# Transformer forward pass with sliding-window, pooling, differential and stick-breaking mixing

A Trainium2 kernel in raw Bass, and a series of changes to it. Each change is traced through the code, then its result is given.

The sync engine streams weight pairs into the two halves of `raw`. Weights and activations are held as high and low parts (`WH`/`WL`, `XH`/`XL`, `MH`/`ML`), and the PE sums three products per tile in `U`, whose results are counted by `psum_done` and `result_taken`. Attention scores are formed in `Z`, transposes pass through `PP` and head outputs collect in `O`, with the scalar and vector engines doing exponentials, masks, scans and normalisation through `ea`, `cc`, `tb` and `sq`. GPSIMD builds the masks and sums squares for the norms, and the feed-forward part runs as a `Fori` loop over blocks. Ordering between engines is by explicit semaphore counts, and `after` makes an engine wait for its own last instruction.

## The inputs

The reference program's inputs, by name, type and shape:

~~~text
x: float32 [1, 512, 1024]
norm_g: float32 [2, 1024]
attn_w_in: float32 [1, 1024, 2560]
attn_sinks: float32 [1, 16]
attn_w_out: float32 [1, 1024, 1024]
pool_w_in: float32 [1, 1024, 2048]
pool_w_mix: float32 [1, 4, 256, 256]
pool_scale: float32 [1, 1024]
pool_w_out: float32 [1, 1024, 1024]
final_g: float32 [1024]
w_in_2: float32 [2, 1024, 3072]
w_o_2: float32 [2, 1024, 1024]
attn_norm_2: float32 [2, 1024]
subln_norm_2: float32 [2, 128]
lam_q1_2: float32 [2, 64]
lam_k1_2: float32 [2, 64]
lam_q2_2: float32 [2, 64]
lam_k2_2: float32 [2, 64]
mlp_norm_2: float32 [2, 1024]
w_ff1_2: float32 [2, 1024, 4096]
w_ff2_2: float32 [2, 4096, 1024]
final_norm_2: float32 [1024]
~~~

## The kernel

This version passes the check below. Parts that the changes do not touch are left out, as marked.

~~~python
import math
from contextlib import ExitStack
import concourse.bass as bass
from concourse import mybir
F32 = mybir.dt.float32
F32R = mybir.dt.float32r
BF16 = mybir.dt.bfloat16
ALU = mybir.AluOpType
ACT = mybir.ActivationFunctionType
P = 128
EPS = 1e-6
NEG = -1e30
class Tally:
    def __init__(self):
        self.n = {}
    def take(self, name, k=1):
        before = self.n.get(name, 0)
        self.n[name] = before + k
        return before
def make_plan(depth):
    tally = Tally()
    def slot(kind, j, results, **more):
        return dict(kind=kind, j=j, t=tally.take("t"), r=tally.take("r", results), n=results, steps=[], **more)
# ... lines 24 to 89 left out
def build(nc, x, norm_g, attn_w_in, attn_sinks, attn_w_out, pool_w_in, pool_w_mix, pool_scale,
          pool_w_out, final_g, w_in_2, w_o_2, attn_norm_2, subln_norm_2, lam_q1_2, lam_k1_2,
          lam_q2_2, lam_k2_2, mlp_norm_2, w_ff1_2, w_ff2_2, final_norm_2, rope_table, out):
    S, D = x.shape[1], x.shape[2]
    KT = D // P
    NB = S // P
    DEPTH = w_in_2.shape[0]
    FF = w_ff1_2.shape[2]
    BLOCKS = FF // D
    plan = make_plan(DEPTH)
    LAST_T = plan["tiles"]
    NS = S + NB
    POOL_W = (2, 4, 8, 16)
    PAD = max(POOL_W)
    ZOFF = {3: 0, 2: 512, 0: 896, 1: 1024}
    CHUNKS = [(0, 512, [3]), (512, 512, [2, 0]), (1024, 256, [1])]
    G_NORM, G_FINAL, G_SCALE, G_ATTN, G_MLP, G_LAST, G_SUB = 0, 16, 24, 32, 48, 64, 72
    GROWS = G_SUB + DEPTH
    with ExitStack() as ctx:
        def sb(name, shape, dt=F32, c=ctx):
            return c.enter_context(nc.sbuf_tensor(name, shape, dt))
        def sem(name):
            return ctx.enter_context(nc.semaphore(name))
        xT = sb("xT", [P, KT, S])
        XH, XL = sb("XH", [P, KT, S], F32R), sb("XL", [P, KT, S], F32R)
        MH, ML = sb("MH", [P, KT, S], F32R), sb("ML", [P, KT, S], F32R)
        raw = sb("raw", [P, 2, KT * 256])
        WH, WL = sb("WH", [P, 4, KT * P], F32R), sb("WL", [P, 4, KT * P], F32R)
# ... lines 118 to 138 left out
        U = ctx.enter_context(nc.psum_tensor("U", [P, 2, 512], F32))
        Z = ctx.enter_context(nc.psum_tensor("Z", [P, 1536], F32))
        PP = ctx.enter_context(nc.psum_tensor("PP", [P, 2, 512], F32))
        O = ctx.enter_context(nc.psum_tensor("O", [P, 512], F32))
# ... lines 143 to 157 left out
        keys, queries, values = (sb(n, [P, 4, S], c=a2) for n in ("keys", "queries", "values"))
        qk = {"dfk": keys, "dfq": queries, "dfv": values, "sbk": keys, "sbq": queries, "sbv": values}
        cs = sb("cs", [P, 2, S], c=a2)
        ea = sb("ea", [P, 3, 1280], c=a2)
# ... lines 162 to 167 left out
        a3.close()
        in_landed, par_landed = sem("in_landed"), sem("par_landed")
        raw_landed = [sem("raw_landed0"), sem("raw_landed1")]
        hi_done, lo_done = sem("hi_done"), sem("lo_done")
        cs_landed, rope_shifted, rope_done = sem("cs_landed"), sem("rope_shifted"), sem("rope_done")
        psum_done, result_taken = sem("psum_done"), sem("result_taken")
        const_ready, const_f = sem("const_ready"), sem("const_f")
        gain_done, gain_ready = sem("gain_done"), sem("gain_ready")
        lam_dot, lam_exp = sem("lam_dot"), sem("lam_exp")
        xh_ready, xg_ready = sem("xh_ready"), sem("xg_ready")
        xt_ready = sem("xt_ready")
        sq_ready, acc_done = sem("sq_ready"), sem("acc_done")
        stat_y, sub_v, sub_y, dfw_ready = sem("stat_y"), sem("sub_v"), sem("sub_y"), sem("dfw_ready")
        z_done, z_free = sem("z_done"), sem("z_free")
        p0_done, p0_free = sem("p0_done"), sem("p0_free")
        p1_done, p1_free = sem("p1_done"), sem("p1_free")
        o_done, o_free = sem("o_done"), sem("o_free")
        negm_ready, exp_done, p_ready = sem("negm_ready"), sem("exp_done"), sem("p_ready")
        gate_e, gate_o = sem("gate_e"), sem("gate_o")
        mh_ready, m_ready = sem("mh_ready"), sem("m_ready")
        sbl_ready, sbd_ready, w_ready = sem("sbl_ready"), sem("sbd_ready"), sem("w_ready")
        ss_ready, od_ready, f_hi = sem("ss_ready"), sem("od_ready"), sem("f_hi")
        u_sq = sem("u_sq")
        dve_step, act_step = sem("dve_step"), sem("act_step")
        stored = sem("stored")
        freed, wo_tiles = {}, set()
        for name, part in plan.items():
            if name in ("attn", "pool") or name[0] == "layer":
                for s in part:
                    freed[s["t"]] = s["r"] + s["n"] * (2 if s["kind"][-1] == "v" and s["t"] % 2 == 0 else 1)
                    if s["kind"] == "wo":
                        wo_tiles.add(s["t"])
            elif name[0] == "ff":
                for i in range(16 * BLOCKS):
                    freed[part[0] + i] = part[1] + i + 1
        all_steps = [st for n, part in plan.items() if n in ("attn", "pool") or n[0] == "layer" for s in part for st in s["steps"]]
        all_stats = [st for st in all_steps if st["op"] == "stat"] + [p for n, p in plan.items() if "stat" in n or "stat" in n[0]]
        all_stats.sort(key=lambda st: st["zd"])
        swa_t_of = {st["h"]: st for st in all_steps if st["op"] == "swa_t"}
        def raw_view(t):
            k = 4 if t in wo_tiles else 8
            n = 4 * 256 // k
            return raw[:, t // 2 % 2, :].rearrange("p (k n) -> p k n", k=k)[:, :, n * (t % 2):n * (t % 2) + n], k
        def w_slot(w, t, k):
            return w[:, t % 4, :].rearrange("p (k n) -> p k n", k=k)
        def rev(ap, z0, z1):
            return ap[:, z0:z1][:, ::-1]
        def rows(w, c0, n=256):
            return w[:, c0:c0 + n].rearrange("(k p) n -> p k n", p=P)
        def pair_sources():
            w = attn_w_in[0]
            cols = [1024, 1280] + [256 * i for i in range(4)] + [1536 + 256 * i for i in range(4)]
            out_ = [rows(w, c) for c in cols]
            out_ += [rows(attn_w_out[0], 256 * i) for i in range(4)]
            out_ += [rows(pool_w_in[0], 256 * i) for i in range(8)]
            out_ += [pool_w_mix[0].rearrange("g (k p) n -> p (g k) n", p=P)]
            out_ += [rows(pool_w_out[0], 256 * i) for i in range(4)]
            layers = []
            for l in range(DEPTH):
                w = w_in_2[l]
                dfq, sbq, third = 1536, 0, 512
                pairs = []
                for base in (dfq, sbq):
                    for half in range(2):
                        pairs += [rows(w, base + a * third + 256 * half) for a in (1, 0, 2)]
                for r0 in (512, 0):
                    pairs += [w_o_2[l][r0:r0 + 512, c:c + 512].rearrange("(k p) n -> p k n", p=P) for c in (0, 512)]
                layers.append(pairs)
            return out_, layers
        block = ctx.enter_context(nc.Block())
        @block.sync
        def _(sp):
            for s in range(NB):
                sp.dma_start(xin[:, s, :], x[0, s * P:(s + 1) * P, :]).then_inc(in_landed, 16)
            pairs, layers = pair_sources()
            def load(p, src, phase, parity):
                if phase is not None:
                    sp.wait_ge(lo_done, phase)
                k = src.shape[1]
                dst = raw[:, parity, :].rearrange("p (k n) -> p k n", k=k)
                sp.dma_start(dst, src).then_inc(raw_landed[parity], 16)
            p = 0
            for src in pairs[:2]:
                load(p, src, None, p % 2)
                p += 1
            params = [(grow[G_NORM:G_NORM + 16, :], norm_g.rearrange("l (k p) -> (l k) p", p=P)),
                      (grow[G_FINAL:G_FINAL + 8, :], final_g.rearrange("(k p) -> k p", p=P)),
                      (grow[G_SCALE:G_SCALE + 8, :], pool_scale.rearrange("l (k p) -> (l k) p", p=P)),
                      (grow[G_ATTN:G_ATTN + 16, :], attn_norm_2.rearrange("l (k p) -> (l k) p", p=P)),
                      (grow[G_MLP:G_MLP + 16, :], mlp_norm_2.rearrange("l (k p) -> (l k) p", p=P)),
                      (grow[G_LAST:G_LAST + 8, :], final_norm_2.rearrange("(k p) -> k p", p=P)),
                      (grow[G_SUB:G_SUB + DEPTH, :], subln_norm_2)]
            for dst, src in params:
                sp.dma_start(dst, src).then_inc(par_landed, 16)
            sp.dma_start(sink[:], attn_sinks[0].partition_broadcast(P)).then_inc(par_landed, 16)
            for i, v in enumerate((lam_q1_2, lam_k1_2, lam_q2_2, lam_k2_2)):
                sp.dma_start(lamv[:, i, :], v.rearrange("l d -> (l d)").partition_broadcast(P)).then_inc(par_landed, 16)
            for src in pairs[2:]:
                load(p, src, 2 * p - 2, p % 2)
                p += 1
            for l in range(DEPTH):
                for src in layers[l]:
                    load(p, src, 2 * p - 2, p % 2)
                    p += 1
                with sp.Fori(0, BLOCKS) as b:
                    for i in range(8):
                        if i < 4:
                            src = w_ff1_2[l][:, bass.ds(b * D + 256 * i, 256)].rearrange("(k p) n -> p k n", p=P)
                        else:
                            c = 256 * (i - 4)
                            src = w_ff2_2[l][bass.ds(b * D, D), c:c + 256].rearrange("(k p) n -> p k n", p=P)
                        load(None, src, b * 16 + (2 * (p + i) - 2), (p + i) % 2)
                p += 8 * BLOCKS
            for s in range(NB):
                sp.wait_ge(result_taken, plan["last_r"] + 2 * s + 2)
                sp.dma_start(out[0, s * P:(s + 1) * P, :], yrow[:, s, :]).then_inc(stored, 16)
            sp.wait_ge(stored, 16 * NB)
        @block.gpsimd
        def _(pool):
            g = nc.gpsimd
            g.memset(ident[:], 0.0)
            g.memset(identb[:], 0.0)
            g.memset(ones[:], 1.0)
            g.memset(mean_w[:], 1.0 / D)
            g.memset(mask_sw[:], 0.0)
            g.memset(mask_sb[:], 0.0)
            g.memset(mask_df[:], 0.0)
            for s in range(PAD):
                last = g.memset(inv_n[:, s:s + 1], 1.0 / (s + 1))
            last.then_inc(const_f, 1)
            pool.wait_ge(const_f, 1)
            g.memset(mask_df[0:64, 448:512], NEG)
            for m in (ident, identb):
                g.affine_select(out=m[:], in_=m[:], compare_op=ALU.not_equal, fill=1.0, base=0,
                                pattern=[[-1, P]], channel_multiplier=1)
            g.affine_select(out=mask_sw[:, 0:P], in_=mask_sw[:, 0:P], compare_op=ALU.is_gt, fill=NEG,
                            base=0, pattern=[[1, P]], channel_multiplier=-1)
            g.affine_select(out=mask_sw[:, P:256], in_=mask_sw[:, P:256], compare_op=ALU.is_ge, fill=NEG,
                            base=0, pattern=[[-1, P]], channel_multiplier=1)
            g.affine_select(out=mask_sb[:], in_=mask_sb[:], compare_op=ALU.is_gt, fill=NEG,
                            base=0, pattern=[[-1, P]], channel_multiplier=1).then_inc(const_ready, 1)
            for s in range(4 + 2 * DEPTH):
                if s:
                    pool.wait_ge(z_done, all_stats[s - 1]["zd"] + 1)
                if s in (3, 5):
                    before = plan["pool"][-1]["r"] + 1 if s == 3 else plan["ff", 0][1]
                    pool.wait_ge(result_taken, before)
                    pool.dma_start(cs[:], rope_table).then_inc(cs_landed, 16)
                for kt in range(KT):
                    n = KT * s + kt
                    pool.wait_ge(sq_ready, n + 1)
                    if kt == 0:
                        g.tensor_copy(acc[:], sq[:, n % 2, :]).then_inc(acc_done, 1)
                    else:
                        pool.wait_ge(acc_done, n)
                        g.tensor_tensor(acc[:], acc[:], sq[:, n % 2, :], ALU.add).then_inc(acc_done, 1)
        @block.scalar
        def _(act):
# ... lines 326 to 328 left out
            def after(ins):
                count["step"] += 1
                ins.then_inc(act_step, 1)
                act.wait_ge(act_step, count["step"])
            def conv(t, loop=None):
# ... lines 334 to 342 left out
                src, shape = raw_view(t)
                a.activation(w_slot(WH, t, shape), src, ACT.Copy).then_inc(hi_done, 1)
            def prep(row, kt, r, first=False):
                if r is None:
                    act.wait_ge(xt_ready, kt + 1)
                else:
                    act.wait_ge(result_taken, r + 1)
                if row is not None:
                    if first:
                        act.wait_ge(gain_ready, 1)
                    a.activation(XH[:, kt, :], xT[:, kt, :], ACT.Copy, scale=gain[:, row + kt:row + kt + 1]).then_inc(xh_ready, 1)
                n = count["sq"]
                if n >= 2:
                    act.wait_ge(acc_done, n - 1)
                a.activation(sq[:, n % 2, :], xT[:, kt, :], ACT.Square).then_inc(sq_ready, 1)
                count["sq"] += 1
            def stat(st):
                act.wait_ge(z_free, st["z"] + 1)
                after(a.activation(rstd[:], ms[:], ACT.Ln))
                a.activation(rstd[:], rstd[:], ACT.Exp, scale=-0.5).then_inc(stat_y, 1)
            def mh(src, j, dst=None, **kw):
                a.activation((dst or MH)[:, j, :], src, ACT.Copy, **kw).then_inc(mh_ready, 1)
                count["mh"] += 1
            def swa_exp(h):
# ... lines 367 to 373 left out
                a.activation(small[:, 20 + 8 * (h % 2):24 + 8 * (h % 2)], small[:, 8 * (h % 2):8 * (h % 2) + 4], ACT.Exp,
                             bias=sink[:, h:h + 1]).then_inc(exp_done, 1)
            def swa_steps(s, half):
                for st in s["steps"]:
                    if st.get("half") != half or st["op"] != "swa_t":
                        continue
                    act.wait_ge(p0_done, st["p0"] + 1)
                    a.activation(pt0[:, 0:512], PP[:, 0, :], ACT.Copy).then_inc(p0_free, 1)
                for st in s["steps"]:
                    if st.get("half") == half and st["op"] == "swa_qk":
                        swa_exp(st["h"])
                for st in s["steps"]:
                    if st.get("half") == half and st["op"] == "swa_t" and st["h"] % 2:
                        act.wait_ge(o_done, st["o"] + 1)
                        a.activation(oraw[:, st["h"] // 2, :], O[:], ACT.Copy).then_inc(o_free, 1)
            def layer_begin(s, l):
                for st in s["steps"]:
                    if st["op"] == "sb_o":
                        act.wait_ge(o_done, st["o"] + 1)
                        mh(O[:], st["h"] // 2)
                    if st["op"] == "df_f":
                        d = st["h"]
                        act.wait_ge(o_done, [y["o"] for x in plan["layer", l] for y in x["steps"] if y["op"] == "t" and y["df"] and y["h"] == d][0] + 1)
                        act.wait_ge(dfw_ready, 4 * l + d + 1)
                        for n in range(NB):
                            i = a.activation(sq[:, 1, n * P:(n + 1) * P], O[:, n * P:(n + 1) * P], ACT.Square,
                                             scale=small[:, 24 + n:25 + n], accum_out=small[:, 40 + n:41 + n])
                        i.then_inc(ss_ready, 1)
                        act.wait_ge(sub_v, 4 * l + d + 1)
                        after(a.activation(small[:, 52:56], small[:, 44:48], ACT.Ln))
                        a.activation(small[:, 52:56], small[:, 52:56], ACT.Exp, scale=-0.5).then_inc(sub_y, 1)
                for st in s["steps"]:
                    if st["op"] == "sb_qk":
                        for c, (c0, cn, _) in enumerate(CHUNKS):
                            act.wait_ge(z_done, st["zd"] + c + 1)
                            e = ea[:, 0, c0:c0 + cn]
                            after(a.activation(e, Z[:, c0:c0 + cn], ACT.Abs))
                            after(a.activation(e, e, ACT.Exp, scale=-1.0))
                            a.activation(e, e, ACT.Ln, bias=1.0).then_inc(sbl_ready, 1)
                    if st["op"] == "df_qk":
                        act.wait_ge(negm_ready, count["negm"] + 1)
                        count["negm"] += 1
                        m = st["m"]
                        for n in range(NB):
                            r = ea[:, m, ZOFF[n]:ZOFF[n] + P * (n + 1)]
                            i = a.activation(r, r, ACT.Exp, bias=small[:, 4 * m + n:4 * m + n + 1],
                                             accum_out=small[:, 16 + 4 * m + n:17 + 4 * m + n])
                        i.then_inc(exp_done, 1)
            def layer_end(s, l):
                for st in s["steps"]:
                    if st["op"] == "sb_qk":
                        for c, (c0, cn, _) in enumerate(CHUNKS):
                            act.wait_ge(sbd_ready, count["sbd"] + 1)
                            count["sbd"] += 1
                            a.activation(ea[:, 1 + st["h"] % 2, c0:c0 + cn], ea[:, 1 + st["h"] % 2, c0:c0 + cn], ACT.Exp).then_inc(w_ready, 1)
                for st in s["steps"]:
                    if st["op"] == "df_f":
                        act.wait_ge(p0_done, st["p0"] + 1)
                        mh(PP[:, 0, :], 4 + st["h"], scale=gain[:, G_SUB + l:G_SUB + l + 1])
                    if st["op"] == "t":
                        act.wait_ge(p0_done, st["p0"] + 1)
                        a.activation(pt[:, :, 384:512], PP[:, 0, :].rearrange("p (k q) -> p k q", q=P), ACT.Copy).then_inc(p0_free, 1)
                        act.wait_ge(p0_done, st["p0"] + 2)
                        a.activation(pt[:, 0:2, 128:256], PP[:, 0, 0:256].rearrange("p (k q) -> p k q", q=P), ACT.Copy).then_inc(p0_free, 1)
            act.wait_ge(lam_dot, 2 * DEPTH)
            a.activation(lame[:], lamd[:], ACT.Exp).then_inc(lam_exp, 1)
            conv(0)
            conv(1)
            for kt in range(KT):
                prep(G_NORM, kt, kt, True)
            for s in plan["attn"]:
                t, j = s["t"], s["j"]
                kind = s["kind"]
                conv(t + 2)
                for st in s["steps"]:
                    if st["op"] == "stat":
                        stat(st)
                for half in range(2):
                    swa_steps(s, half)
                if kind == "z":
                    if j >= 1:
                        act.wait_ge(gate_o, j)
                        mh(tb[:, 1, :], j - 1)
                    act.wait_ge(result_taken, s["r"] + 1)
                    a.activation(sq[:, j % 2, :], tb[:, 0, :], ACT.Exp, scale=-1.0).then_inc(gate_e, 1)
                    if j == 7:
                        act.wait_ge(gate_o, 8)
                        mh(tb[:, 1, :], 7)
                if kind == "out":
                    prep(G_NORM + 8, j, s["r"])
            for s in plan["pool"]:
                t, j, kind = s["t"], s["j"], s["kind"]
                conv(t + 2)
                for st in s["steps"]:
                    stat(st)
                if kind == "pu":
                    act.wait_ge(gate_o, 8 + j + 1)
                    mh(pf[:, j % 2, :], j)
                if kind == "pz":
                    act.wait_ge(result_taken, s["r"] + 1)
                    a.activation(sq[:, j % 2, :], tb[:, 0, :], ACT.Exp, scale=-1.0).then_inc(gate_e, 1)
                if kind == "mix":
                    for i in range(4):
                        act.wait_ge(result_taken, s["r"] + i + 1)
                        mh(tb[:, i % 2, :], 2 * i + j, XH)
                if kind == "out":
                    prep(None, j, s["r"])
            stat(plan["mid_stat"])
            for kt in range(KT):
                prep(G_ATTN, kt, None)
            for l in range(DEPTH):
                for s in plan["layer", l]:
                    t, j = s["t"], s["j"]
                    conv(t + 2)
                    for st in s["steps"]:
                        if st["op"] == "stat":
                            stat(st)
                    layer_begin(s, l)
                    layer_end(s, l)
                    if s["kind"] in ("dfk", "dfq"):
                        act.wait_ge(psum_done, s["r"] + 1)
                        act.wait_ge(result_taken, s["r"])
                        for q in range(4):
                            o = q ^ 1
                            i = a.activation(tb[32 * q:32 * q + 32, 0, :], U[32 * o:32 * o + 32, s["r"] % 2, :], ACT.Copy)
                        i.then_inc(rope_shifted, 1)
                    if s["kind"] == "wo" and s["second"]:
                        for i in range(2):
                            prep(G_MLP + 8 * l, 2 * (j - 4) + i, s["r"] + i)
                stat(plan["ff_stat", l])
                t0, r0 = plan["ff", l]
                loop_r[0] = r0 - t0
                m0 = count["mh"]
                def ff_block(b, last):
                    for i in range(16):
                        if not (last and i >= 14):
                            conv(t0 + i + 2, b)
                        if i < 8:
                            act.wait_ge(result_taken, b * 16 + (r0 + i + 1))
                            a.activation(sq[:, i % 2, :], tb[:, i % 2, :], ACT.Square).then_inc(u_sq, 1)
                            a.activation(MH[:, i, :], tb[:, i % 2, :], ACT.Square).then_inc(mh_ready, 1)
                if l < DEPTH - 1:
                    with act.Fori(0, BLOCKS) as b:
                        ff_block(b, False)
                else:
                    with act.Fori(0, BLOCKS - 1) as b:
                        ff_block(b, False)
                    ff_block(BLOCKS - 1, True)
                count["mh"] += 8 * BLOCKS
                for kt in range(KT):
                    prep(G_ATTN + 8 * (l + 1) if l < DEPTH - 1 else None, kt, r0 + 16 * BLOCKS - 1)
            stat(plan["last_stat"])
        @block.vector
        def _(dve):
            v = nc.vector
            loop_r = [0]
            count = dict(step=0, xh=0, xg=0, exp=0, gate_e=0, mh=0, stat=0, sbl=0, usq=0, ss=0)
            def after(ins):
                count["step"] += 1
                ins.then_inc(dve_step, 1)
                dve.wait_ge(dve_step, count["step"])
# ... lines 535 to 548 left out
            def prep_lo(row, kt):
                count["xh"] += 1
                dve.wait_ge(xh_ready, count["xh"])
                v.scalar_tensor_tensor(out=XL[:, kt, :], in0=xT[:, kt, :], scalar=gain[:, row + kt:row + kt + 1],
                                       in1=XH[:, kt, :].bitcast(F32), op0=ALU.mult, op1=ALU.subtract).then_inc(xg_ready, 1)
            def stat(st):
                dve.wait_ge(z_done, st["zd"] + 1)
                v.tensor_scalar(ms[:, 0:S], Z[:, 0:S], EPS, None, ALU.add)
                count["stat"] += 1
                v.tensor_scalar(ms[:, S:NS], Z[:, 512:512 + NB], EPS, None, ALU.add).then_inc(z_free, 1)
                dve.wait_ge(z_free, st["z"] + 1)
                dve.wait_ge(stat_y, count["stat"])
                after(v.tensor_tensor(nt[:], rstd[:], rstd[:], ALU.mult))
                after(v.tensor_tensor(nt[:], nt[:], ms[:], ALU.mult))
                after(v.tensor_scalar(nt[:], nt[:], -0.5, 1.5, ALU.mult, ALU.add))
                after(v.tensor_tensor(rstd[:], rstd[:], nt[:], ALU.mult))
# ... lines 565 to 573 left out
            def low(full, j, dst=None, hi=None):
                count["mh"] += 1
                dve.wait_ge(mh_ready, count["mh"])
                v.tensor_tensor((dst or ML)[:, j, :], full, (hi or MH)[:, j, :].bitcast(F32), ALU.subtract).then_inc(m_ready, 1)
# ... lines 578 to 614 left out
            def layer_begin(s, l):
                for st in s["steps"]:
                    if st["op"] == "sb_o":
                        count["mh"] += 1
                        dve.wait_ge(mh_ready, count["mh"])
                        j = st["h"] // 2
                        v.tensor_tensor(ML[:, j, :], O[:], MH[:, j, :].bitcast(F32), ALU.subtract).then_inc(m_ready, 1)
                        dve.wait_ge(m_ready, count["mh"])
                        dve.sem_inc(o_free, 1)
                    if st["op"] == "df_f":
                        count["ss"] += 1
                        dve.wait_ge(ss_ready, count["ss"])
                        lam_init = 0.8 - 0.6 * math.exp(-0.3 * l)
                        after(v.tensor_scalar(small[:, 44:48], small[:, 40:44], 1.0 / P, EPS, ALU.mult, ALU.add))
                        v.tensor_copy(small[:, 48:52], small[:, 44:48]).then_inc(sub_v, 1)
                        dve.wait_ge(sub_v, count["ss"])
                        dve.wait_ge(sub_y, count["ss"])
                        after(v.tensor_tensor(small[:, 56:60], small[:, 52:56], small[:, 52:56], ALU.mult))
                        after(v.tensor_tensor(small[:, 56:60], small[:, 56:60], small[:, 44:48], ALU.mult))
                        after(v.tensor_scalar(small[:, 56:60], small[:, 56:60], -0.5, 1.5, ALU.mult, ALU.add))
                        after(v.tensor_tensor(small[:, 56:60], small[:, 56:60], small[:, 52:56], ALU.mult))
                        after(v.scalar_tensor_tensor(out=small[:, 56:60], in0=small[:, 56:60], scalar=1.0 - lam_init,
                                                     in1=small[:, 24:28], op0=ALU.mult, op1=ALU.mult))
                        for n in range(NB):
                            i = v.tensor_scalar(tb[:, 1, n * P:(n + 1) * P], O[:, n * P:(n + 1) * P], small[:, 56 + n:57 + n], None, ALU.mult)
                        i.then_inc(od_ready, 1)
                        dve.wait_ge(od_ready, count["ss"])
                        dve.sem_inc(o_free, 1)
                for st in s["steps"]:
                    if st["op"] == "df_qk":
                        m = st["m"]
                        dve.wait_ge(z_done, st["zd"] + 1)
                        if 4 * l + st["h"]:
                            dve.wait_ge(dfw_ready, 4 * l + st["h"])
                        for n in range(NB):
                            w = P * (n + 1)
                            i = v.tensor_tensor_reduce(ea[:, m, ZOFF[n]:ZOFF[n] + w], Z[:, ZOFF[n]:ZOFF[n] + w], mask_df[:, 512 - w:512],
                                                       1.0, -3.0e38, ALU.add, ALU.max, small[:, 32 + 4 * m + n:33 + 4 * m + n])
                        i.then_inc(z_free, 1)
                        dve.wait_ge(z_free, st["z"] + 1)
                        v.tensor_scalar(small[:, 4 * m:4 * m + 4], small[:, 32 + 4 * m:36 + 4 * m], -1.0, None, ALU.mult).then_inc(negm_ready, 1)
                    if st["op"] == "sb_qk":
                        if st["h"] == 0:
                            dve.wait_ge(dfw_ready, 4 * l + 4)
                        for c, (c0, cn, blocks) in enumerate(CHUNKS):
                            count["sbl"] += 1
                            dve.wait_ge(sbl_ready, count["sbl"])
                            e, z = ea[:, 0, c0:c0 + cn], Z[:, c0:c0 + cn]
                            after(v.scalar_tensor_tensor(out=e, in0=z, scalar=0.0, in1=e, op0=ALU.max, op1=ALU.add))
                            for n in blocks:
                                z0, z1 = ZOFF[n], ZOFF[n] + P * (n + 1)
                                i = v.tensor_tensor_scan(rev(cc, z0, z1), ones[:].to_broadcast([P, z1 - z0]), rev(ea[:, 0, :], z0, z1), 0.0, ALU.mult, ALU.add)
                            after(i)
                            v.tensor_tensor(ea[:, 1 + st["h"] % 2, c0:c0 + cn], z, cc[:, c0:c0 + cn], ALU.subtract).then_inc(sbd_ready, 1)
                        dve.wait_ge(sbd_ready, count["sbl"])
                        dve.sem_inc(z_free, 1)
            def layer_end(s, l):
                for st in s["steps"]:
                    if st["op"] == "df_qk":
                        count["exp"] += 1
                        dve.wait_ge(exp_done, 16 + count["exp"])
                        if st["m"] == 1:
                            after(v.reciprocal(small[:, 24:32], small[:, 16:24]))
                            after(v.scalar_tensor_tensor(out=small[:, 8:12], in0=small[:, 16:20], scalar=neglam[:, l:l + 1],
                                                         in1=small[:, 28:32], op0=ALU.mult, op1=ALU.mult))
                            for n in range(NB):
                                z0, z1 = ZOFF[n], ZOFF[n] + P * (n + 1)
                                i = v.scalar_tensor_tensor(out=cc[:, z0:z1], in0=ea[:, 1, z0:z1], scalar=small[:, 8 + n:9 + n],
                                                           in1=ea[:, 0, z0:z1], op0=ALU.mult, op1=ALU.add)
                            i.then_inc(dfw_ready, 1)
                for st in s["steps"]:
                    if st["op"] == "df_f":
                        count["mh"] += 1
                        dve.wait_ge(mh_ready, count["mh"])
                        j = 4 + st["h"]
                        v.scalar_tensor_tensor(out=ML[:, j, :], in0=PP[:, 0, :], scalar=gain[:, G_SUB + l:G_SUB + l + 1],
                                               in1=MH[:, j, :].bitcast(F32), op0=ALU.mult, op1=ALU.subtract).then_inc(m_ready, 1)
                        dve.wait_ge(m_ready, count["mh"])
                        dve.sem_inc(p0_free, 1)
                    if st["op"] == "t":
                        dve.wait_ge(p1_done, st["p1"] + 1)
                        v.tensor_copy(pt[:, 0:3, 256:384], PP[:, 1, 0:384].rearrange("p (k q) -> p k q", q=P))
                        v.tensor_copy(pt[:, 0, 0:128], PP[:, 1, 384:512]).then_inc(p1_free, 1)
# ... lines 698 to 720 left out
            def add_x(ps, kt, last, r):
                i = v.tensor_tensor(xT[:, kt, :], xT[:, kt, :], ps, ALU.add)
                i.then_inc(result_taken, 1)
                if last:
                    dve.wait_ge(result_taken, r + 1)
            def gate(j, base):
                e = sq[:, j % 2, :]
                dve.wait_ge(gate_e, base + j + 1)
                after(v.tensor_scalar(e, e, 1.0, None, ALU.add))
                after(v.reciprocal(e, e))
            for s in plan["attn"]:
# ... lines 732 to 755 left out
                elif kind == "z":
                    v.tensor_tensor(tb[:, 0, :], ps, rb, ALU.mult).then_inc(result_taken, 1)
                    dve.wait_ge(o_free, j + 1)
                    gate(j, 0)
                    after(v.tensor_tensor(tb[:, 1, :], tb[:, 0, :], sq[:, j % 2, :], ALU.mult))
                    v.tensor_tensor(tb[:, 1, :], tb[:, 1, :], oraw[:, j, :], ALU.mult).then_inc(gate_o, 1)
                    dve.wait_ge(gate_o, j + 1)
                    if j == 7:
                        low(tb[:, 1, :], 7)
# ... lines 765 to 768 left out
            for s in plan["pool"]:
# ... lines 770 to 775 left out
                if kind == "pu":
# ... lines 777 to 789 left out
                    v.scalar_tensor_tensor(out=pf[:, j % 2, :], in0=pad[:, src, PAD:], scalar=1.0 / w, in1=pad[:, 0, PAD:],
                                           op0=ALU.mult, op1=ALU.subtract).then_inc(gate_o, 1)
                    dve.wait_ge(gate_o, 8 + j + 1)
                    low(pf[:, j % 2, :], j)
                elif kind == "pz":
                    v.tensor_tensor(tb[:, 0, :], ps, rb, ALU.mult).then_inc(result_taken, 1)
                    gate(j, 8)
                    after(v.scalar_tensor_tensor(out=sz[:, j, :], in0=tb[:, 0, :], scalar=gain[:, G_SCALE + j:G_SCALE + j + 1],
                                                 in1=sq[:, j % 2, :], op0=ALU.mult, op1=ALU.mult))
                elif kind == "mix":
                    for i in range(4):
                        if i:
                            ps = result(r + i)
                        c = 2 * i + j
                        v.tensor_tensor(tb[:, i % 2, :], ps, sz[:, c, :], ALU.mult).then_inc(result_taken, 1)
                        dve.wait_ge(result_taken, r + i + 1)
                        low(tb[:, i % 2, :], c, XL, XH)
# ... lines 807 to 816 left out
            for l in range(DEPTH):
                for s in plan["layer", l]:
# ... lines 819 to 830 left out
                    if kind in ("dfk", "dfq"):
# ... lines 832 to 836 left out
                        if kind == "dfq":
                            after(v.tensor_tensor(tb[:, 0, :], tb[:, 0, :], qk[kind][:, j, :], ALU.add))
                            v.tensor_scalar(qk[kind][:, j, :], tb[:, 0, :], scale, None, ALU.mult).then_inc(result_taken, 1)
                        else:
                            v.tensor_tensor(qk[kind][:, j, :], tb[:, 0, :], qk[kind][:, j, :], ALU.add).then_inc(result_taken, 1)
                    elif kind == "sbk":
                        v.tensor_tensor(qk[kind][:, j, :], ps, rb, ALU.mult).then_inc(result_taken, 1)
# ... lines 844 to 865 left out
                def ff_block(b, last):
                    for i in range(16):
# ... lines 868 to 870 left out
                        if i < 8:
# ... lines 872 to 874 left out
                            dve.wait_ge(mh_ready, b * 8 + (m0 + i + 1))
                            v.tensor_tensor(ML[:, i, :], sq[:, i % 2, :], MH[:, i, :].bitcast(F32), ALU.subtract).then_inc(m_ready, 1)
                        else:
                            v.tensor_tensor(xT[:, i - 8, :], xT[:, i - 8, :], ps, ALU.add).then_inc(result_taken, 1)
# ... lines 879 to 888 left out
                for kt in range(KT):
                    if l == DEPTH - 1:
                        v.tensor_scalar(xf[:, kt, :], xT[:, kt, :], gain[:, G_LAST + kt:G_LAST + kt + 1], None, ALU.mult).then_inc(xt_ready, 1)
                if l < DEPTH - 1:
                    for kt in range(KT):
# ... lines 894 to 900 left out
        def _(pe):
# ... lines 902 to 910 left out
            def three(o, wh, wl, xh, xl, first, last, **kw):
                mm(o, wl, xh, start=first, stop=False, **kw)
                mm(o, wh, xl, start=False, stop=False, **kw)
                return mm(o, wh, xh, start=False, stop=last, **kw)
# ... lines 915 to 967 left out
            def stat(st):
                pe.wait_ge(acc_done, KT * (stats[0] + 1))
                stats[0] += 1
                if st["z"]:
                    pe.wait_ge(z_free, st["z"])
                mm(Z[:, 0:S], mean_w[:], acc[:], start=True, stop=True)
                for n in range(NB):
                    i = mm(Z[:, 512 + n:513 + n], acc[:, P * n:P * n + P], mean_w[:, 0:1], start=True, stop=True)
                i.then_inc(z_done, 1)
            stats = [0]
            pe.wait_ge(const_ready, 1)
            pe.wait_ge(par_landed, 16 * 12)
            nc.tensor.transpose(Z[:, 0:GROWS], grow[:], ident[0:GROWS, 0:GROWS]).then_inc(gain_done, 1)
            pe.wait_ge(in_landed, 16 * NB)
            for kt in range(KT):
# ... lines 983 to 1052 left out
            for s in plan["pool"]:
# ... lines 1054 to 1060 left out
                if kind == "out" and s["j"] == 0:
                    kts = [0, 2, 4, 6, 1, 3, 5, 7]
                    ready = {"sem": m_ready, **{c: 16 + n + 1 for n, c in enumerate(kts)}}
                for part in tile_parts(s, kts=kts, ready=ready):
                    part()
                for st in s["steps"]:
                    stat(st)
            stat(plan["mid_stat"])
            def pair_slot(l, kind, j):
                return [s for s in plan["layer", l] if s["kind"] == kind and s["j"] == j][0]
            def qk_step(st, l):
                df = st["op"] == "df_qk"
                name = "df" if df else "sb"
                j, b = (st["h"], 64 * st["m"]) if df else (st["h"] // 2, 64 * (st["h"] % 2))
                pe.wait_ge(result_taken, pair_slot(l, name + "q", j)["r"] + 1)
                pe.wait_ge(z_free, st["z"])
                rows_ = slice(b, b + 64)
                for c, (_, _, blocks) in enumerate(CHUNKS):
                    for n in blocks:
                        z0, w = ZOFF[n], P * (n + 1)
                        i = mm(Z[:, z0:z0 + w], qk[name + "q"][rows_, j, P * n:P * n + P], qk[name + "k"][rows_, j, 0:w],
                               start=True, stop=True)
                        if not df:
                            i = mm(Z[:, z0 + w - P:z0 + w], identb[:], mask_sb[:], start=False, stop=True, skip_group_check=True)
                    if not df:
                        i.then_inc(z_done, 1)
                if df:
                    i.then_inc(z_done, 1)
            def t_src(st):
                return cc[:] if st["df"] else ea[:, 1 + st["h"] % 2, :]
            def t1(st, l):
                w = t_src(st)
                if st["df"]:
                    pe.wait_ge(dfw_ready, 4 * l + st["h"] + 1)
                else:
                    pe.wait_ge(w_ready, 3 * (8 * l + st["h"]) + 3)
                pe.wait_ge(p0_free, st["p0"])
                for k in range(4):
                    i = nc.tensor.transpose(PP[:, 0, P * k:P * k + P], w[:, P * k:P * k + P], ident[:])
                i.then_inc(p0_done, 1)
# ... lines 1101 to 1104 left out
            def t2(st):
                w = t_src(st)
                pe.wait_ge(p0_free, st["p0"] + 1)
                for k in range(2):
                    i = nc.tensor.transpose(PP[:, 0, P * k:P * k + P], w[:, 1024 + P * k:1152 + P * k], ident[:])
                i.then_inc(p0_done, 1)
# ... lines 1111 to 1194 left out
INPUTS = ["x", "norm_g", "attn_w_in", "attn_sinks", "attn_w_out", "pool_w_in", "pool_w_mix", "pool_scale",
          "pool_w_out", "final_g", "w_in_2", "w_o_2", "attn_norm_2", "subln_norm_2", "lam_q1_2", "lam_k1_2",
          "lam_q2_2", "lam_k2_2", "mlp_norm_2", "w_ff1_2", "w_ff2_2", "final_norm_2"]
def kernel(**inputs):
# ... lines 1199 to 1203 left out
    for name in INPUTS:
        a = np.ascontiguousarray(inputs[name])
        arrays["in_" + name] = a
        args.append(nc.dram_tensor("in_" + name, a.shape, mybir.dt.from_np(a.dtype), kind="ExternalInput").ap())
# ... lines 1208 to 1213 left out
    args.append(nc.dram_tensor("in_rope_table", table.shape, mybir.dt.float32, kind="ExternalInput").ap())
    args.append(nc.dram_tensor("out_x", inputs["x"].shape, mybir.dt.float32, kind="ExternalOutput").ap())
# ... lines 1216 to 1218 left out
~~~

## The check

Each version is built for the chip and then run in the instruction-level simulator with its race detector on. The run must end, and the outputs must be finite and agree with the reference within bounds. A version can fail by a data race (a PSUM bank conflict among them), a semaphore race, a deadlock, NaN or inf, wrong values, a read of memory that it has not written, or a refusal by the build. The simulator fills memory that was never written with NaN and refuses most reads of bytes that still belong to an earlier tile.

## Change 1, to the kernel above

~~~diff
--- before.py
+++ after.py
@@ -654,8 +654,6 @@
                         dve.wait_ge(z_free, st["z"] + 1)
                         v.tensor_scalar(small[:, 4 * m:4 * m + 4], small[:, 32 + 4 * m:36 + 4 * m], -1.0, None, ALU.mult).then_inc(negm_ready, 1)
                     if st["op"] == "sb_qk":
-                        if st["h"] == 0:
-                            dve.wait_ge(dfw_ready, 4 * l + 4)
                         for c, (c0, cn, blocks) in enumerate(CHUNKS):
                             count["sbl"] += 1
                             dve.wait_ge(sbl_ready, count["sbl"])
~~~

The change removes the vector engine's wait for `dfw_ready` to reach `4 * l + 4`, which stood before the chunk loop of the first `sb_qk` step in each layer. Two things are to be checked: whether the last differential head's vector write of `cc` and reads of `ea` are complete before `sb_qk` overwrites those buffers, and whether the PE transposes of `cc` finish before `tensor_tensor_scan` writes it.

`dfw_ready` is raised only by VectorE, on the last `cc[:, z0:z1]` mix of each head. The removed line was VectorE waiting for its own work, so the head-3 mixes stand earlier in its stream. The first `sb_qk` write there is the `scalar_tensor_tensor` into `e`, behind `sbl_ready` and so behind ScalarE's Abs, which overwrites the same bytes of `ea[:, 0]` first. Abs waits for `z_done`, and nothing behind that can come from beyond the removed line, where VectorE stands until `sbl_ready`. In the race-clean kernel Abs therefore follows the mixes without that line, and `sbl_ready` passes the order on. The scan into `cc` and the subtract into `ea[:, 1]` follow `after`, whose instruction sits behind the mixes in a queue that the Trainium skill's page "PSUM — Partial Sum Buffer" calls strict FIFO.

The PE reads `cc` through `t_src`; it waits on `dfw_ready` but does not raise it. A count of `4 * l + 4` says that `cc` is written, not that it has been read. The removed line did not order the scan after the transposes of head 3's weights; that order runs wholly through waits that stay.

Verdict: it passes the check.

Result: the version passed the check.

## Change 2, to the kernel above

~~~diff
--- before.py
+++ after.py
@@ -489,14 +489,14 @@
                         if st["op"] == "stat":
                             stat(st)
                     layer_begin(s, l)
-                    layer_end(s, l)
                     if s["kind"] in ("dfk", "dfq"):
                         act.wait_ge(psum_done, s["r"] + 1)
-                        act.wait_ge(result_taken, s["r"])
+                        n = 8 * l + (j if s["kind"] == "dfk" else 4 + j)
                         for q in range(4):
                             o = q ^ 1
                             i = a.activation(tb[32 * q:32 * q + 32, 0, :], U[32 * o:32 * o + 32, s["r"] % 2, :], ACT.Copy)
                         i.then_inc(rope_shifted, 1)
+                    layer_end(s, l)
                     if s["kind"] == "wo" and s["second"]:
                         for i in range(2):
                             prep(G_MLP + 8 * l, 2 * (j - 4) + i, s["r"] + i)
~~~

The change moves the scalar engine's `layer_end` call behind the rope copies, drops their wait on `result_taken` and computes an `n` that nothing shown reads. Two things are to be checked: whether the PE can reach `psum_done` at `s["r"] + 1` without anything the scalar `layer_end` of that slot signals, and whether earlier vector reads of `tb[:, 0, :]` are complete before the rope copies overwrite it.

`pair_sources` loads `a` in the order `(1, 0, 2)`, keys before queries, and `qk_step` waits for the `result_taken` of the query tile. In the first `dfk` slots of layer 0, `j` 0 and 1, no score exists yet, so `layer_end` has no step to serve. Its move withholds nothing from the PE there, and `psum_done` reaches `s["r"] + 1`.

Each rope slot issues four copies into `tb[:, 0, :]`, 32 partitions each. None carries `after`; only the fourth raises `rope_shifted`, which VectorE's work answers with `result_taken`. The removed `act.wait_ge(result_taken, s["r"])` was ScalarE's notice that the previous slot's copies had been completed and read. What is left, `psum_done`, reports only the PE: `U` has two buffers, chosen by `s["r"] % 2`, so result r can finish while result r-1 is still being taken.

In slot `j` = 1 the `q` = 0 copy then writes `tb[0:32, 0, :]` with nothing ordering it after slot `j` = 0's `q` = 0 copy of the same bytes, a data race. VectorE's read of `tb[:, 0, :]` into `qk[kind][:, j, :]` loses its protection too.

Verdict: it fails with a data race.

Result: the version failed with a data race.

~~~text
RaceCondition: Single-core race (core 0)
WRITE(tb) without proper synchronization with prior op WRITE(tb) which is Activation instruction #267, but this WRITE is only synchronized with Activation instructions through #265.
Prior Instruction I-1118 : ACT Activation wait:S[psum_done]>=71 out=[dt.float32@tb_set:[[1024, 32], [1, 512]]] in=[dt.float32@U_set+32768:[[1024, 32], [1, 512]], 0, 1, 0] func=ActivationFunctionType.Copy 
Current Instruction I-1126 : ACT Activation wait:S[psum_done]>=72 out=[dt.float32@tb_set:[[1024, 32], [1, 512]]] in=[dt.float32@U_set+33280:[[1024, 32], [1, 512]], 0, 1, 0] func=ActivationFunctionType.Copy 
~~~

## Change 3, to the kernel above

~~~diff
--- before.py
+++ after.py
@@ -455,7 +455,8 @@
                         act.wait_ge(gate_o, j)
                         mh(tb[:, 1, :], j - 1)
                     act.wait_ge(result_taken, s["r"] + 1)
-                    a.activation(sq[:, j % 2, :], tb[:, 0, :], ACT.Exp, scale=-1.0).then_inc(gate_e, 1)
+                    after(a.activation(sq[:, j % 2, :], tb[:, 0, :], ACT.Exp, scale=-1.0))
+                    a.activation(sq[:, j % 2, :], sq[:, j % 2, :], ACT.Copy, bias=1.0).then_inc(gate_e, 1)
                     if j == 7:
                         act.wait_ge(gate_o, 8)
                         mh(tb[:, 1, :], 7)
~~~

The change makes the scalar engine, in the attention `z` slots, follow its Exp into `sq[:, j % 2, :]` with an in-place Copy that adds 1.0, and moves the `gate_e` increment onto that Copy. Two things are to be checked: whether the Copy reads `sq` only after the Exp has completed, and whether the value whose reciprocal `gate` takes is one plus the exponential.

The Exp now goes through `after`, which attaches `act_step` to it and makes ScalarE wait for that count. The Copy is issued only once the Exp has completed, so its in-place read of `sq[:, j % 2, :]` sees finished exponentials. `gate_e` still rises once per `z` slot, now on the Copy, and `gate(j, 0)` waits for `j + 1`. The hand-over to VectorE is ordered and the counts agree.

The Trainium skill's page "ScalarE: Activation LUTs" gives an activation as `func(scale * in + bias)`, so the Copy leaves 1 + exp(-z) in `sq`. `gate` is untouched by the diff: its first instruction is `v.tensor_scalar(e, e, 1.0, None, ALU.add)`, and only then comes `v.reciprocal(e, e)`. The one is added twice, and the reciprocal is of 2 + exp(-z).

At z = 0 the gate becomes 1/3 instead of 1/2, and for large z it tends to 1/2 instead of 1. `tb[:, 1, :]` carries this through the product with `oraw[:, j, :]` for all eight `z` slots and on into the output projection. The pool's `pz` slots keep a plain Exp, so their gate formula stays right. The outputs are wrong by far more than rounding.

Verdict: it gives wrong values.

Result: the version gave wrong values.

~~~text
output 0 (1, 512, 1024): relative error 1.954e-01 (under 2e-2 is asked for); farthest at (0, 20, 647): 3.364365339279175 for -3.9220895767211914
~~~
